# A change to a kernel

A Trainium2 kernel in raw Bass. Each change is traced through the code before it is run; then its result is given, and at the end why.

## The inputs

From the reference program:

~~~python
D_MODEL = 1024
BATCH = 1
SEQ = 1024
DEPTH = 1
GRID_W = 64
CTX_LEN = 256
H_A = 8
KV_A = 2
G_A = H_A // KV_A
DH_A = 64
WINDOW = 128
BLOCK = 128
BAND = BLOCK + 2 * WINDOW
H_B = 8
NOPE_B = 64
ROPE_B = 32
V_B = 64
Q_RANK = 384
KV_RANK = 256
MLA_SCALE = (NOPE_B + ROPE_B) ** -0.5
W_QA = H_A * DH_A
W_KA = KV_A * DH_A
W_VA = KV_A * DH_A
IN_WIDTHS = (W_QA, W_KA, W_VA, Q_RANK, KV_RANK, ROPE_B)
IN_DIM = sum(IN_WIDTHS)
SPLIT_POINTS = tuple(int(v) for v in np.cumsum(IN_WIDTHS)[:-1])
MIX_DIM = H_A * DH_A + H_B * V_B
N_EXPERTS = 16
CAP_FACTOR = 2
D_FF = 512
ROPE_BASE = 10000.0
EPS = 1e-6
CHUNK = 64
GDN_HEADS = 4
GDN_DK = 128
GDN_DV = 128
GDN_CONV = 4
ATT_HEADS = 8
ATT_DH = 64
ATT_BAND = 9
REL_CLIP = 128
D_FF_2 = 2816
FFN_CONV = 3
KEY_A = GDN_HEADS * GDN_DK
VAL_A = GDN_HEADS * GDN_DV
WIDTH_B = ATT_HEADS * ATT_DH
IN_SIZES = (KEY_A, KEY_A, VAL_A, VAL_A, GDN_HEADS, GDN_HEADS,
            WIDTH_B, WIDTH_B, WIDTH_B, D_MODEL, D_MODEL)
D_IN = sum(IN_SIZES)
def setup_inputs(seed=0):
    out = dict(first_inputs(seed))
    for name, value in second_inputs(seed + 1).items():
        if name != "x":
            out[name + "_2"] = value
    return out
def setup_inputs(seed=0):
    import zlib
    import numpy as np
    out = dict(_drawn_inputs(seed))
    spreads = {}
    factors = {'ctx': 2.696,
     'b_mod': 6.66,
     'norm_attn': 8.0,
     'norm_ffn': 6.896,
     'sink': 8.0,
     'q_norm': 8.0,
     'kv_norm': 8.0,
     'w_q_up': 2.856,
     'norm_mix_w_2': 4.714,
     'gdn_norm_w_2': 7.558,
     'norm_ffn_w_2': 13.36,
     'conv_ffn_b_2': 14.256,
     'norm_final_w_2': 7.48,
     'rel_bias_2': 3.419}
    for name, (base, spread) in spreads.items():
        noise = np.random.default_rng([zlib.crc32(name.encode()), seed]).standard_normal(out[name].shape)
        drawn = base * np.exp(spread * noise) if base else spread * noise
        out[name] = __import__('jax').numpy.asarray(drawn.astype(out[name].dtype))
    for name, factor in factors.items():
        out[name] = (out[name] * factor).astype(out[name].dtype)
    return out
~~~

## The kernel

This version passes the check below. Parts that the changes do not touch are left out, as marked.

~~~python
import numpy as np
import concourse.bass as bass
from concourse import mybir
F32 = mybir.dt.float32
BF16 = mybir.dt.bfloat16
U32 = mybir.dt.uint32
I32 = mybir.dt.int32
ALU = mybir.AluOpType
ACT = mybir.ActivationFunctionType
AX = mybir.AxisListType
P = 128
D = 1024
KD = D // P
SEQ, CTX = 1024, 256
NT, NC = SEQ // P, CTX // P
NK = NT + NC
# ... lines 17 to 48 left out
        self.ps = nc.alloc_psum_tensor("banks", [P, 8 * BANK], F32)
# ... lines 50 to 61 left out
    def area(self, name, at, *shape, dtype=F32, parts=P):
        n = int(np.prod(shape)) * (2 if dtype == BF16 else 4) // 4
        assert at + n <= self.words, (name, at, n, self.words)
        return self.nc.alloc_sbuf_tensor_at(name, [parts, *shape], dtype, offset=self.base + 4 * at)
    def bank(self, b, n=BANK):
        return self.ps[:, BANK * b:BANK * b + n]
def transpose_groups(c, name, groups, ident):
    nc = c.nc
    tp, by_act, by_dve = (c.sem(f"{name}_{x}") for x in ("transposed", "out_act", "out_dve"))
    with nc.Block(no_gpsimd_drain=True) as block:
        @block.tensor
        def _(pe):
            for i, (pieces, target, _, _) in enumerate(groups):
                if i >= 8:
                    pe.wait_ge((by_act, by_dve)[i % 2], (i - 8) // 2 + 1)
                for j, piece in enumerate(pieces):
                    m = target.shape[0]
                    last = nc.tensor.transpose(c.ps[0:m, BANK * (i % 8) + P * j:BANK * (i % 8) + P * j + P],
                                               piece, ident[:, :])
                last.then_inc(tp, 1)
        @block.scalar
        def _(act):
            for i in range(0, len(groups), 2):
                pieces, target, scale, shift = groups[i]
                act.wait_ge(tp, i + 1)
                src = c.ps[0:target.shape[0], BANK * (i % 8):BANK * (i % 8) + P * len(pieces)]
                nc.scalar.activation(target, src, ACT.Identity, scale=1.0 if scale is None else scale,
                                     bias=0.0 if shift is None else shift).then_inc(by_act, 1)
        @block.vector
        def _(dve):
            for i in range(1, len(groups), 2):
                pieces, target, scale, shift = groups[i]
                dve.wait_ge(tp, i + 1)
                src = c.ps[0:target.shape[0], BANK * (i % 8):BANK * (i % 8) + P * len(pieces)]
                if shift is not None:
                    ins = nc.vector.tensor_scalar(target, src, scale, shift, ALU.mult, ALU.add)
# ... lines 98 to 104 left out
        last = nc.tensor.matmul(out[32 * (q % 4):32 * (q % 4) + 32, :], silu[:, q, :], w[:, q, :], start=q < 4, stop=q >= 4, skip_group_check=True)
    return last
def first_rows(c, k, d, x, later_x, ring, part):
# ... lines 108 to 112 left out
    with nc.Block(no_gpsimd_drain=True) as block:
# ... lines 114 to 149 left out
        def _(pe):
# ... lines 151 to 161 left out
            for q in range(KD):
                if q == 4:
                    pe.wait_ge(scales, 1)
                for j in range(4):
                    last = nc.tensor.transpose(c.bank(q)[:, P * j:P * j + P], x[:, j, P * q:P * q + P], k.ident[:, :])
# ... lines 167 to 191 left out
def project_in(c, k, d, x, junk, slab, part):
# ... lines 193 to 195 left out
    mm, vec, copied, sq, scaled, sd, rs, link, turn = (c.sem(f"in_{s}") for s in
# ... lines 197 to 213 left out
    with nc.Block(no_gpsimd_drain=True) as block:
# ... lines 215 to 225 left out
        def _(pe):
            def turn(slot):
                for i in (2 * slot, 2 * slot + 1):
                    t0, n, q = groups[i]
                    pe.wait_ge(normed, t0 + n - 4)
                    if i >= 2:
                        pe.wait_ge((by_act, by_dve)[i % 2], i // 2)
                    for j in range(n):
                        last = nc.tensor.transpose(bank_of(i)[:, P * j:P * j + P], x[:, t0 - 4 + j, P * q:P * q + P], k.ident[:, :])
                    last.then_inc(turned, 1)
# ... lines 236 to 255 left out
            for t in range(NK):
# ... lines 257 to 262 left out
                for cut, (i, a, b) in enumerate(cuts):
# ... lines 264 to 273 left out
                    if cut < len(slots.get(t, ())):
                        turn(slots[t][cut])
# ... lines 276 to 282 left out
        def _(dve):
            step = Chain(dve, turn)
# ... lines 285 to 318 left out
            def turned_out(slot):
                i = 2 * slot + 1
                dve.wait_ge(turned, i + 1)
                scale, shift = factors(i)
                nc.vector.tensor_scalar(target(i), bank_of(i), scale, shift, ALU.mult, ALU.add).then_inc(by_dve, 1)
# ... lines 324 to 354 left out
        def _(act):
# ... lines 356 to 363 left out
            def turned_out(slot):
                i = 2 * slot
                act.wait_ge(turned, i + 1)
                scale, shift = factors(i)
                nc.scalar.activation(target(i), bank_of(i), ACT.Identity, scale=scale, bias=shift).then_inc(by_act, 1)
# ... lines 369 to 463 left out
class Pair:
    def __init__(self, q, keys, values, out, masks=(), sink=None, bias=None):
        self.q, self.keys, self.values, self.out = q, keys, values, out
        self.masks, self.sink, self.bias = masks, sink, bias
        self.tiles = len(values[0])
def attend_pairs(c, k, name, pairs, bufs, bias_in=None, before=None):
# ... lines 470 to 473 left out
    prob, probT, col, pre = bufs
# ... lines 475 to 477 left out
    for s, pair in enumerate(pairs):
        mine = []
        for i, a in enumerate(range(0, 2 * pair.tiles, 4)):
# ... lines 481 to 483 left out
            pieces.append((s, a, min(4, 2 * pair.tiles - a), e, by[e]))
        of_pair.append(mine)
    def second(u):
        return 2 * BANK if pairs[u].tiles <= 4 else 2 * BANK - P
# ... lines 488 to 490 left out
    def both(u):
        at = SET * BANK * (u % 2)
        return c.ps[:, at:at + 2 * second(u)].rearrange("p (e m) -> p e m", e=2)[:, :, 0:P * pairs[u].tiles]
# ... lines 494 to 508 left out
    def tile_of(s, i):
        pair = pairs[s]
        return prob[:, s % 3, i // pair.tiles, P * (i % pair.tiles):P * (i % pair.tiles) + P]
    with nc.Block(no_gpsimd_drain=True) as block:
# ... lines 513 to 515 left out
        def _(pe):
            def turn(s, part):
                for g in of_pair[s][part]:
                    _, a, m, _, _ = pieces[g]
                    pe.wait_ge(evened, 2 * s + 1 + (a + m - 1) // pairs[s].tiles)
                    if use_of_piece[g] >= 2:
                        pe.wait_ge(*freed[use_of_piece[g] - 2])
                    for j in range(m):
                        last = nc.tensor.transpose(turn_bank(g, P * m)[:, P * j:P * j + P], tile_of(s, a + j), k.ident[:, :])
                    last.then_inc(turned, 1)
            n_apart = 0
            for s in range(-2, n + 1):
                u = s + 2
                if u < n:
# ... lines 530 to 533 left out
                    for e, a, key in pair.keys:
                        m = key.shape[-1]
                        bank = (e * second(u) + a) // BANK
                        if pair.tiles > 4 and e == 1 and a == 0:
# ... lines 538 to 541 left out
                        if pair.tiles > 4 and e == 0 and a == BANK:
# ... lines 543 to 548 left out
                if 0 <= s < n:
                    turn(s, slice(0, 2))
                if s >= 1:
# ... lines 552 to 559 left out
                    tiles = pairs[v].tiles
                    for j in range(tiles):
                        for e in range(2):
                            last = nc.tensor.matmul(out[64 * e:64 * e + 64, :], pairs[v].values[e][j],
                                             probT[:, v % 2, P * (e * tiles + j):P * (e * tiles + j) + P],
                                             start=j == 0, stop=j == tiles - 1, skip_group_check=True)
                    last.then_inc(mixed, 1)
                if 0 <= s < n:
                    turn(s, slice(2, 3))
# ... lines 569 to 577 left out
        def _(dve):
# ... lines 579 to 586 left out
            for s in range(-2, n + 1):
                u = s + 2
                if u < n:
# ... lines 590 to 597 left out
                    else:
# ... lines 599 to 602 left out
                        m = P * pair.tiles
                        for e in range(2):
                            step.put(nc.vector.tensor_tensor_reduce(out=pre[:, u % 2, e, 0:m], in0=scores(u, e, 0, m), in1=pair.bias[e],
                                                                    scale=1.0, scalar=NEG, op0=ALU.add, op1=ALU.max,
                                                                    accum_out=st[:, 0, e:e + 1]))
                        step.wait()
                        nc.vector.tensor_scalar(st[:, 1, :], st[:, 0, :], -1.0, None, ALU.mult).then_inc(negmax, 1)
                    if u:
                        inverse(u - 1)
                if u == n:
                    inverse(n - 1)
                if s >= 1:
                    v = s - 1
                    dve.wait_ge(mixed, v + 1)
                    nc.vector.tensor_copy(pairs[v].out, product(v)).then_inc(taken, 1)
                if 0 <= s < n:
                    piece_out(dve, s, 1, nc.vector.tensor_copy, out_dve)
        @block.gpsimd
        def _(pool):
            for s, pair in enumerate(pairs):
                m = P * pair.tiles
                pool.wait_ge(inverted, s + 1)
                for e in range(2):
                    nc.gpsimd.tensor_tensor(prob[:, s % 3, e, 0:m], prob[:, s % 3, e, 0:m], col[:, s % 4, 0, e:e + 1].to_broadcast([P, m]),
                                            ALU.mult).then_inc(evened, 1)
        @block.scalar
        def _(act):
            for s in range(-2, n):
                if s >= 0:
                    piece_out(act, s, 0, lambda o, i: nc.scalar.activation(o, i, ACT.Identity), out_act)
                u = s + 2
                if u < n:
                    pair, st = pairs[u], col[:, u % 4]
                    act.wait_ge(negmax, u + 1)
                    if pair.sink is not None:
                        nc.scalar.activation(st[:, 4, :], st[:, 3, :], ACT.Exp).then_inc(sunk, 1)
                    if u >= 3:
                        act.wait_ge(turned, of_pair[u - 3][-1] + 1)
                    m = P * pair.tiles
                    for e in range(2):
                        nc.scalar.activation(prob[:, u % 3, e, 0:m], scores(u, e, 0, m) if pre is None else pre[:, u % 2, e, 0:m],
                                             ACT.Exp, bias=st[:, 1, e:e + 1], accum_out=st[:, 2, e:e + 1]).then_inc(exped, 1)
class Query:
    def __init__(self, q, keys, values, out):
        self.q, self.keys, self.values, self.out = q, keys, values, out
def attend_by_keys(c, k, name, units, bufs, before=None):
    nc = c.nc
    scored, evicted, maxed, turned, negmax, spread, shifted, exped, summed, mixed, totalled, inverted, spread_back, taken = (
        c.sem(f"{name}_{s}") for s in ("scored", "evicted", "maxed", "turned", "negmax", "spread", "shifted", "exped", "summed", "mixed",
# ... lines 652 to 662 stand in the diff
        return prob[:, u % 2, 2 * i:2 * i + 2, :]
    def product(u):
        return c.bank(6 + u % 2)
    with nc.Block(no_gpsimd_drain=True) as block:
        @block.sync
        def _(sp):
            before(sp, scored)
        @block.tensor
        def _(pe):
# ... lines 672 to 688 stand in the diff
                if u:
                    pe.wait_ge(shifted, 5 * u)
                for i in range(4):
                    last = nc.tensor.transpose(c.bank(5)[:, P * i:P * i + P], col[:, u % 2, 0, i:i + 1].to_broadcast([P, P]), k.ident[:, :])
                last.then_inc(spread, 1)
            def mix(u, j):
                pe.wait_ge(exped, 5 * u + j // 2 + 1)
                if j == 0 and u >= 2:
                    pe.wait_ge(taken, u - 1)
                for e in range(2):
                    last = nc.tensor.matmul(product(u)[64 * e:64 * e + 64, 0:QB], units[u].values[e][j], tile(u, j)[:, QB * e:QB * e + QB],
                                            start=j == 0, stop=j == NK - 1, skip_group_check=True)
                last.then_inc(mixed, 1)
            def total(u):
                pe.wait_ge(summed, 5 * u + 5)
                if u == 0:
                    pe.wait_ge(ready, 1)
                for i in range(4):
                    last = nc.tensor.matmul(product(u)[:, QB + i:QB + i + 1], acc[:, u % 2, 0, P * i:P * i + P], k.one[:, :],
                                            start=True, stop=True, skip_group_check=True)
                last.then_inc(totalled, 1)
            def spread_inverse(u):
                pe.wait_ge(inverted, u + 1)
                for j in range(2):
                    for e in range(2):
                        last = nc.tensor.matmul(product(u)[64 * e:64 * e + 64, QB + P * j:QB + P * j + P],
# ... lines 715 to 750 stand in the diff
                    dve.wait_ge(spread, u - 1)
                nc.vector.reduce_max(col[:, u % 2, 0, :], c.bank(4).rearrange("p (i m) -> p i m", i=4), AX.X, negate=True).then_inc(negmax, 1)
# ... lines 753 to 760 stand in the diff
                if u >= 2:
                    dve.wait_ge(spread_back, u - 1)
                nc.vector.reciprocal(col[:, u % 2, 1, :], product(u)[:, QB:QB + 4]).then_inc(inverted, 1)
            def take(u):
                dve.wait_ge(spread_back, u + 1)
                dve.wait_ge(mixed, NK * u + NK)
# ... lines 767 to 785 stand in the diff
                for i in range(1, 5):
                    pool.wait_ge(exped, 5 * u + i + 1)
                    if i == 1:
                        if u >= 2:
                            pool.wait_ge(totalled, u - 1)
                        nc.gpsimd.tensor_tensor(acc[:, u % 2], tiles(u, 0), tiles(u, 1), ALU.add).then_inc(summed, 1)
                    else:
                        pool.wait_ge(summed, 5 * u + i - 1)
                        nc.gpsimd.tensor_tensor(acc[:, u % 2], acc[:, u % 2], tiles(u, i), ALU.add).then_inc(summed, 1)
                pool.wait_ge(summed, 5 * u + 4)
                nc.gpsimd.tensor_tensor(acc[:, u % 2, 0, :], acc[:, u % 2, 0, :], acc[:, u % 2, 1, :], ALU.add).then_inc(summed, 1)
        @block.scalar
        def _(act):
            def evict(u, j):
                g = NK * u + j
                act.wait_ge(scored, g + 1)
                if u >= 2:
                    act.wait_ge(mixed, NK * (u - 2) + j + 1)
                    act.wait_ge(summed, 5 * (u - 2) + max(j // 2, 1))
                nc.scalar.activation(tile(u, j), score_bank(g), ACT.Identity).then_inc(evicted, 1)
# ... lines 806 to 819 stand in the diff
    F = k.F
    x_all, later_x = c.area("x_all", F, 4, D), c.area("x_later", F + 36096, 6, D)
    k.hT = c.area("hT", F + 10240, KD, SEQ)
    k.hcT = c.area("hcT", F + 18432, KD, CTX)
    k.w_in = [c.area(f"w_in{i}", F + 20480 + 4096 * i, KD, n) for i, n in enumerate((512, 512, W_IN - 1024))]
    k.junk = k.tmp
    k.w_in_in = [c.sem(f"w_in_in{i}") for i in range(3)]
    k.w_out_in = [c.kept_sem(f"w_out_in{i}") for i in range(2)]
    k.late_in = c.sem("late_constants_in")
    k.tile_in = [c.kept_sem(f"tile_in{t}") for t in range(NK)]
    k.up_in = {"q": c.sem("w_q_up_in"), "kv": c.sem("w_kv_up_in")}
    first_rows(c, k, d, x_all, later_x, c.area("wmod_ring", F + 32000, 3, KD, BANK), c.area("mod_parts", F + 44288, 4, BANK))
    k.qk_tok = c.area("qk_tok", F, NK, 640)
    k.lat_tok = c.area("lat_tok", F + 33024, NK, 640)
    k.kr_key = c.area("kr_key", F + 6400, NK, ROPE)
    k.v_a = c.area("v_a", F + 6720, NK, 128)
    k.raw = c.area("raw", F + 8000, 2, 928)
    k.lstat = c.area("lstat", F + 9856, 3, NK, 2)
    project_in(c, k, d, later_x, c.area("junk_in", F + 32000, D), c.area("wmod_slab", F + 42240, KD, BANK), c.area("mod_part", F + 46336, BANK))
    k.qT_a = c.area("qT_a", F + 10240, 4, SEQ)
    k.kT_a = c.area("kT_a", F + 14336, NK * P)
    k.cqT = c.area("cqT", F + 20480, KQ, SEQ)
    k.ckvT = c.area("ckvT", F + 23552, KKV, NK * P)
    k.w_q_up = c.area("w_q_up", F + 26112, KQ, 768)
    k.w_kv_up = c.area("w_kv_up", F + 28416, KKV, 1024)
    groups = []
    for t0 in (0, 4):
        for j in range(4):
            groups.append(([k.qk_tok[:, t, P * j:P * j + P] for t in g(t0)], k.qT_a[:, j, P * t0:P * t0 + BANK], DA ** -0.5, None))
        groups.append(([k.qk_tok[:, t, 512:640] for t in g(t0)], k.kT_a[:, CTX + P * t0:CTX + P * t0 + BANK], None, None))
        for q in range(KQ):
            groups.append(([k.lat_tok[:, t, 256 + P * q:256 + P * q + P] for t in g(t0)], k.cqT[:, q, P * t0:P * t0 + BANK],
                           k.q_norm[:, q:q + 1], None))
        for q in range(KKV):
            groups.append(([k.lat_tok[:, t, P * q:P * q + P] for t in g(t0)], k.ckvT[:, q, CTX + P * t0:CTX + P * t0 + BANK],
                           k.kv_norm[:, q:q + 1], None))
    groups.append(([k.qk_tok[:, t, 512:640] for t in (8, 9)], k.kT_a[:, 0:CTX], None, None))
    for q in range(KKV):
        groups.append(([k.lat_tok[:, t, P * q:P * q + P] for t in (8, 9)], k.ckvT[:, q, 0:CTX], k.kv_norm[:, q:q + 1], None))
    transpose_groups(c, "turn_in", groups, k.ident)
    k.OT = c.area("OT", F + 38832, KD, SEQ)
    bufs = (c.area("prob", F + 30464, 3, 2, 5 * P), c.area("probT", F + 34304, 2, 10 * P), c.area("softmax_columns", F + 36864, 4, 5, 2), None)
    def up_weights(sp):
        sp.dma_start(k.w_q_up[:, :, :], d["w_q_up"]).then_inc(k.up_in["q"], 16)
        sp.dma_start(k.w_kv_up[:, :, :], d["w_kv_up"]).then_inc(k.up_in["kv"], 16)
    pairs = []
    for j in range(4):
        for qt in range(NT):
            lo, hi = max(qt - 1, 0), min(qt + 1, NT - 1)
            band = [k.kT_a[64 * e:64 * e + 64, CTX + P * lo:CTX + P * (hi + 1)] for e in range(2)]
            ctx = [k.kT_a[64 * e:64 * e + 64, 0:CTX] for e in range(2)]
            m = P * (hi - lo + 1)
            if m == 3 * P:
                keys = [(0, 2 * BANK // 2, band[0][:, 2 * P:3 * P]), (1, CTX, band[1]), (0, 0, ctx[0]), (1, P, ctx[1][:, P:CTX]),
                        (0, CTX, band[0][:, 0:2 * P]), (1, 0, ctx[1][:, 0:P])]
            else:
                keys = [(0, 0, ctx[0]), (1, 0, ctx[1]), (0, CTX, band[0]), (1, CTX, band[1])]
            masks = []
            for e in range(2):
                if lo < qt:
                    masks.append((e, CTX, k.mask_prev[:, :]))
                if hi > qt:
                    masks.append((e, CTX + P * (hi - lo), k.mask_next[:, :]))
            tiles = [0, 1] + [NC + t for t in range(lo, hi + 1)]
            pairs.append(Pair([k.qT_a[64 * e:64 * e + 64, j, P * qt:P * qt + P] for e in range(2)], keys,
                              [[k.v_a[:, t, 64 * e:64 * e + 64] for t in tiles] for e in range(2)],
                              k.OT[:, j, P * qt:P * qt + P], masks,
                              k.sink[:, :].rearrange("p (e j) -> p j e", e=2)[:, j, :]))
    attend_pairs(c, k, "window", pairs, bufs, before=up_weights)
    k.b_tok = c.area("b_tok", F + 6720, NK, HB, QKB)
    k.qT_b = c.area("qT_b", F + 30464, HB, SEQ, parts=QKB)
    project_up(c, k, d, "q")
    groups = [([k.b_tok[:, t, h, :] for t in g(t0)], k.qT_b[:, h, P * t0:P * t0 + BANK], QKB ** -0.5, None)
              for t0 in (0, 4) for h in range(HB)]
    transpose_groups(c, "turn_qb", groups, k.ident)
    k.v_b = c.area("v_b", F + 14400, NK, 512)
    project_up(c, k, d, "kv")
    k.kT_b = c.area("kT_b", F + 19520, HB, NK * P, parts=QKB)
    groups = [([k.b_tok[:, t, h, :] for t in ts], k.kT_b[:, h, P * ts[0]:P * ts[0] + P * len(ts)], None, None)
# ... lines 899 to 905 stand in the diff
                   k.OT[:, 4 + i, 2 * P * qb:2 * P * qb + 2 * P]) for i in range(HB // 2) for qb in range(NT // 2)]
    k.w_out = [c.area("w_out0", F + 19520, KD, BANK), c.area("w_out1", F + 5120, KD, BANK)]
    def out_weights(sp, scored):
        sp.wait_ge(scored, NK * len(units) // 2)
        sp.dma_start(k.w_out[0][:, :, :], d["w_out"][0]).then_inc(k.w_out_in[0], 16)
    attend_by_keys(c, k, "latent", units, bufs, before=out_weights)
def mix_and_route(c, k, d):
    nc = c.nc
    product, gated, summed, squared, rooted, inverted, normed, turned, h_by_act, h_by_dve, logits = (
        c.sem(f"mix_{s}") for s in ("product", "gated", "summed", "squared", "rooted", "inverted", "normed", "turned", "h_by_act", "h_by_dve",
                                    "logits"))
    shifted, exped, soft, lists, ranked, listed, link = (
        c.sem(f"route_{s}") for s in ("shifted", "exped", "soft", "lists", "ranked", "listed", "link"))
    xn_out, y_out, router_in = [c.sem(f"xn_out{i}") for i in range(4)], c.sem("x1_out"), c.sem("router_in")
    x1, xn, h2T, junk, stat = k.x1, k.xn, k.h2T, k.junk, k.stat
    aff, affT, vals, idxs, idxf, rev, cols, sel = k.route
    wg, wu, wd = k.expert_w
    rated, rows_out = c.sem("route_rated"), c.sem("route_rows_out")
    slab_in, slab_summed, slab_out, gate_made, gate_out = (c.sem(f"gate_f_{s}") for s in ("slab_in", "summed", "copied", "made", "out"))
    NR = CAP // 8
    def rated_rows(t):
        return c.bank(7 - t // 4)[:, BANK // 2 + P * (t % 2):BANK // 2 + P * (t % 2) + P]
    with nc.Block(no_gpsimd_drain=True) as block:
        @block.sync
        def _(sp):
            for t in range(NT):
                sp.dma_start(x1[:, t, :], d["x"][0, P * t:P * t + P, :]).then_inc(k.tile_in[t], 16)
            sp.dma_start(k.w_out[1][:, :, :], d["w_out"][1]).then_inc(k.w_out_in[1], 16)
            sp.dma_start(k.w_router[:, :, :], d["w_router"]).then_inc(router_in, 16)
            sp.dma_start(k.pick16[:, :], d["pick16"]).then_inc(router_in, 16)
            sp.dma_start(wg[0][:, :, :], d["w_gate"][0]).then_inc(k.wg_in[0], 16)
            sp.dma_start(wu[0][:, :, :], d["w_up"][0]).then_inc(k.wg_in[0], 16)
            sp.dma_start(wd[0][:, :, :], d["w_down"][0]).then_inc(k.wd_in[0], 16)
            sp.wait_ge(product, NT)
            sp.dma_start(k.gate_slab[0][:, :, :], d["w_mod"][10]).then_inc(slab_in, 16)
            for t in range(NT):
                sp.wait_ge(normed, t + 1)
                sp.dma_start(k.xn_dram[P * t:P * t + P, :], xn[:, t % 4, :]).then_inc(xn_out[t % 4], 16)
                sp.dma_start(k.y_dram[P * t:P * t + P, :], x1[:, t, :]).then_inc(y_out, 16)
            sp.wait_ge(product, 2 * NT)
            sp.dma_start(k.gate_slab[1][:, :, :], d["w_mod"][11]).then_inc(slab_in, 16)
            sp.dma_start(wg[1][:, :, :], d["w_gate"][1]).then_inc(k.wg_in[1], 16)
            sp.dma_start(wu[1][:, :, :], d["w_up"][1]).then_inc(k.wg_in[1], 16)
            sp.wait_ge(slab_summed, 1)
            sp.dma_start(wd[1][:, :, :], d["w_down"][1]).then_inc(k.wd_in[1], 16)
            sp.wait_ge(slab_summed, 2)
            sp.wait_ge(y_out, 16 * NT)
            sp.dma_start(wg[2][:, :, :], d["w_gate"][2]).then_inc(k.wg_in[2], 16)
            sp.dma_start(wu[2][:, :, :], d["w_up"][2]).then_inc(k.wg_in[2], 16)
# ... lines 955 to 958 left out
        def _(pe):
            def mix(half, t):
                i = NT * half + t
                if i >= 4:
                    pe.wait_ge(gated, i - 3)
                for q in range(KD):
                    last = nc.tensor.matmul(c.bank(i % 4), k.OT[:, q, P * t:P * t + P], k.w_out[half][:, q, :], start=q == 0, stop=q == KD - 1)
                last.then_inc(product, 1)
            def turn(t):
                pe.wait_ge(normed, t + 1)
                if t:
                    pe.wait_ge(h_by_act, t)
                    pe.wait_ge(h_by_dve, t)
                for q in range(KD):
                    last = nc.tensor.transpose(c.ps[:, 4 * BANK + P * q:4 * BANK + P * q + P], xn[:, t % 4, P * q:P * q + P], k.ident[:, :])
                last.then_inc(turned, 1)
# ... lines 975 to 990 left out
            for t in range(NT):
                mix(0, t)
            pe.wait_ge(k.w_out_in[1], 16)
            pe.wait_ge(router_in, 32)
            for t in range(NT + 3):
                if t < NT:
                    mix(1, t)
                if 0 <= t - 3 < NT:
                    pick(t - 3)
                if 0 <= t - 1 < NT:
                    turn(t - 1)
# ... lines 1002 to 1004 left out
            for j in range(4):
                last = nc.tensor.transpose(c.ps[0:32 + NE, 6 * BANK + P * j:6 * BANK + P * j + P], aff[:, j, :], k.ident[:, :])
# ... lines 1007 to 1012 left out
            for i in range(2):
                pe.wait_ge(slab_out, i + 1)
                nc.tensor.matmul(c.bank(2 + i), k.ident[:, :], k.gate_f[:, BANK * i:BANK * i + BANK], start=True, stop=False)
                nc.tensor.matmul(c.bank(2 + i), k.pick_all[:, :], k.gate_part[i][:, :], start=False, stop=True).then_inc(gate_made, 1)
            pe.wait_ge(ranked, 1)
            for i, (at, src) in enumerate(((0, vals), (0, idxf), (32, rev[0]), (32, rev[1]))):
                last = nc.tensor.transpose(c.bank(i // 2)[:, NE * (i % 2):NE * (i % 2) + NE], src[at:at + NE, :], k.ident[at:at + NE, at:at + NE])
                last.then_inc(listed, 1)
        @block.scalar
        def _(act):
# ... lines 1023 to 1030 left out
            def exponents(b):
                act.wait_ge(shifted, b + 1)
                a = aff[:, :, 32 * b:32 * b + NE]
                nc.scalar.activation(a, a, ACT.Exp).then_inc(exped, 1)
# ... lines 1035 to 1039 left out
            for t in range(NT + 1):
# ... lines 1041 to 1051 left out
                if t == 6:
                    exponents(0)
# ... lines 1054 to 1056 left out
            exponents(1)
# ... lines 1058 to 1064 left out
        def _(dve):
            step = Chain(dve, link)
            def mixed(half, t):
                i = NT * half + t
                at = slice(BANK * half, BANK * half + BANK)
                tmp = k.tmp[:, BANK * (i % 2):BANK * (i % 2) + BANK]
                if half == 0:
# ... lines 1072 to 1127 left out
            for r in range(NR):
                top = vals[:, 8 * r:8 * r + 8]
                step(nc.vector.max(top, affT[:, :]))
                step.put(nc.vector.max_index(idxs[:, 8 * r:8 * r + 8], top, affT[:, :]))
                if r < NR - 1:
                    step(nc.vector.match_replace(affT[:, :], top, affT[:, :], -1.0))
# ... lines 1134 to 1147 left out
def experts(c, k, d):
# ... lines 1149 to 1154 left out
    with nc.Block(no_gpsimd_drain=True) as block:
# ... lines 1156 to 1183 left out
        def _(pe):
            def turn_x(e):
# ... lines 1186 to 1189 left out
                for q in range(KD):
                    last = nc.tensor.transpose(c.ps[:, P * q:P * q + P], x[:, e % 4, P * q:P * q + P], k.ident[:, :])
# ... lines 1192 to 1202 left out
            def turn_h(e):
                pe.wait_ge(s["gated"], e + 1)
                for f in range(KF):
                    last = nc.tensor.transpose(c.ps[:, 4 * BANK + P * f:4 * BANK + P * f + P], h[:, P * f:P * f + P], k.ident[:, :])
                last.then_inc(s["h_turned"], 1)
            def down(e):
# ... lines 1209 to 1212 left out
                for half in range(2):
                    for f in range(KF):
                        last = nc.tensor.matmul(c.bank(5 + half), hT[:, f, :], wd[e % 3][:, f, BANK * half:BANK * half + BANK],
# ... lines 1216 to 1249 left out
        def _(dve):
# ... lines 1251 to 1258 left out
            def result(e):
# ... lines 1260 to 1262 left out
                for half in range(2):
                    at = slice(BANK * half, BANK * half + BANK)
                    nc.vector.scalar_tensor_tensor(y[e % 2][:, at], c.bank(5 + half), k.valT[:, e:e + 1], k.gate_f[:, at],
# ... lines 1266 to 1277 left out
def between_blocks(c, k, d, loads, x, xw, junk, stat, hT, w_z, w_ba, ring, ring_in):
# ... lines 1279 to 1283 left out
    with nc.Block(no_gpsimd_drain=True) as block:
# ... lines 1285 to 1371 left out
        def _(pe):
            for g in range(NT // 2):
# ... lines 1374 to 1377 left out
                for q in range(KD):
                    for j in range(2):
                        last = nc.tensor.transpose(turned_at(g, q)[:, P * j:P * j + P], xw[:, 2 * g + j, P * q:P * q + P], k.ident[:, :])
                last.then_inc(turned, 1)
def first_experts(c, k, d):
    nc, F = c.nc, k.F
# ... lines 1384 to 1418 left out
class Filler:
# ... lines 1420 to 1431 left out
    def multiply(self, pe, key):
        nc = self.c.nc
        while self.n < self.points[key]:
            f, half, q = self.n // 16, self.n // 8 % 2, self.n % 8
            u = self.n // 8
            if q == 0:
                if half == 0:
# ... lines 1439 to 1441 left out
            last = nc.tensor.matmul(self.c.bank(6 + half), self.ring[:, f % 2, q, :], self.hT[:, q, BANK * half:BANK * half + BANK],
# ... lines 1443 to 1446 left out
    def copy_out(self, act, key):
        nc = self.c.nc
        while 8 * (self.out + 1) <= self.points[key]:
            u = self.out
            f, half = u // 2, u % 2
            if f >= self.kept:
                to = self.qkT[:, f, BANK * half:BANK * half + BANK]
            else:
                to = self.stage[f % 2][:, BANK * half:BANK * half + BANK]
                if half == 0 and f >= 2:
                    act.wait_ge(self.stored[f % 2], 16 * (f // 2))
            act.wait_ge(self.product, u + 1)
            nc.scalar.activation(to, self.c.bank(6 + half), ACT.Identity, scale=self.k.qb_scale[:, f:f + 1]).then_inc(self.copied, 1)
# ... lines 1460 to 1467 left out
def delta_gate_rows(c, k, d, hT, w_z, w_ba, ba_rows, z, w_v, T, T3):
# ... lines 1469 to 1472 left out
    with nc.Block(no_gpsimd_drain=True) as block:
# ... lines 1474 to 1481 left out
        def _(pe):
            pe.wait_ge(k.w_z_in, 32)
            for t in range(NT):
# ... lines 1485 to 1489 left out
                if t == 1:
                    for half in range(2):
                        for q in range(KD):
                            g = 32 * (q % 4)
                            last = nc.tensor.matmul(c.bank(4 + half)[g:g + 32, :], w_ba[:, q, :], hT[:, q, BANK * half:BANK * half + BANK],
# ... lines 1495 to 1545 left out
        last = 2 * P * (NT * h + NT - 1) + CHUNK
# ... lines 1547 to 1691 left out
def delta_tokens(c, k, d, hT, w_v, v, qv, kT, v_tile, kd, kbg, vb, rows, fill):
    nc = c.nc
    rows_link = c.sem("first_rows_link")
    linear, exped, logged, gated, sums, exponents, scaled = (c.sem(f"gates_{s}") for s in ("linear", "exp", "log", "gate", "sums", "exponents",
# ... lines 1696 to 1704 left out
    with nc.Block(no_gpsimd_drain=True) as block:
# ... lines 1706 to 1714 left out
        def _(pe):
            def turn(t):
                if t >= 2:
                    pe.wait_ge(used, 3 * (t - 1))
                for h in range(GH):
                    nc.tensor.transpose(c.bank(2 + 2 * (t % 2))[:, P * h:P * h + P], kT[:, h, P * t:P * t + P], k.ident[:, :])
                for h in range(GH):
                    i = 2 * P * (NT * h + t) - CHUNK
                    x = flat[:, i:i + P] if i > 0 else v_tile[:, :]
                    last = nc.tensor.transpose(c.bank(3 + 2 * (t % 2))[:, P * h:P * h + P], x, k.ident[:, :])
                last.then_inc(turned, 1)
            for t in range(NT):
# ... lines 1727 to 1731 left out
                if t == 1:
# ... lines 1733 to 1736 left out
                    turn(0)
                elif t >= 2:
                    turn(t - 1)
            turn(NT - 1)
        @block.gpsimd
        def _(pool):
            step = Chain(pool, rows_link)
            pool.wait_ge(exponents, 1)
# ... lines 1745 to 1747 left out
        def _(act):
# ... lines 1749 to 1765 left out
            act.wait_ge(exponents, 1)
# ... lines 1767 to 1771 left out
        def _(dve):
# ... lines 1773 to 1795 left out
            dve.sem_inc(exponents, 1)
# ... lines 1797 to 1819 left out
    def bank(t, b, n=W):
        return c.bank(3 * (t % 2) + b, n)
# ... lines 1822 to 2046 left out
def gated_norm(c, k, o, z, tmp, cols, oaT, loads, fill):
# ... lines 2048 to 2051 left out
    with nc.Block(no_gpsimd_drain=True) as block:
# ... lines 2053 to 2076 left out
        def _(pe):
            for t in range(NT):
                fill.multiply(pe, ("gnorm", t))
            for t in range(NT):
# ... lines 2081 to 2083 left out
                for h in range(GH):
                    last = nc.tensor.transpose(c.bank(t % 4)[:, P * h:P * h + P], o[:, t, h, :], k.ident[:, :])
# ... lines 2086 to 2098 left out
def mix_branches(c, k, d, hT, aT, bT, big, small, S, T, Ta, Tb, part, pr, sig, w_o, x, slot, xn, norm_row, stat, junk, hT3, ffn_w0):
# ... lines 2100 to 2144 left out
    with nc.Block(no_gpsimd_drain=True) as block:
# ... lines 2146 to 2192 left out
        def _(pe):
            def turn(t):
                pe.wait_ge(normed, t + 1)
                if t:
                    pe.wait_ge(by_act, t)
                    pe.wait_ge(by_dve, t)
                for q in range(KD):
                    last = nc.tensor.transpose(c.ps[:, 4 * BANK + P * q:4 * BANK + P * q + P], xn[:, t % 4, P * q:P * q + P], k.ident[:, :])
                last.then_inc(turned, 1)
# ... lines 2202 to 2224 left out
            for i in range(2 * NT):
                half, t = i // NT, i % NT
                if t == 0:
                    pe.wait_ge(w_o_in[half], 16)
# ... lines 2229 to 2233 left out
                for q in range(KD):
                    if i == 0:
                        pe.wait_ge(mixed, q + 1)
                    last = nc.tensor.matmul(c.bank(i % 4), sig[:, q, P * t:P * t + P], w_o[half][:, q, :], start=q == 0, stop=q == KD - 1)
                last.then_inc(product_o, 1)
                if i >= NT + 1:
                    turn(t - 1)
            turn(NT - 1)
# ... lines 2242 to 2271 left out
        def _(dve):
# ... lines 2273 to 2338 left out
            for i in range(2 * NT):
                half, t = i // NT, i % NT
                cols = slice(H * half, H * half + H)
                if half == 0:
# ... lines 2343 to 2345 left out
                if half:
# ... lines 2347 to 2646 left out
def second_block(c, k, d, out):
# ... lines 2648 to 2678 left out
    M = A + 8192
    g4 = lambda t: list(range(t, t + 4))
    top = c.words - NT * D
# ... lines 2682 to 2684 left out
    between_blocks(c, k, d, loads, c.area("x2", top, NT, D), c.area("x2_weighed", top - NT * D, NT, D),
# ... lines 2686 to 2725 left out
    bufs = (c.area("band_prob", M + 8192, 3, 2, 5 * P), c.area("band_probT", M + 21504, 2, 10 * P), c.area("band_cols", M + 24064, 4, 5, 2),
# ... lines 2727 to 2747 left out
    attend_pairs(c, k, "band", pairs, bufs, bias_in=h_in[1], before=gate_weights)
# ... lines 2749 to 2805 left out
def constants(c, k, d):
# ... lines 2807 to 2818 left out
    k.ident, k.ident_bf = loaded("ident", P), loaded("ident_bf", P, dtype=BF16, late=True)
# ... lines 2820 to 2836 left out
    k.F = at[0]
# ... lines 2838 to 2872 left out
def layout(i):
# ... lines 2874 to 2886 left out
    x["ident"] = np.eye(P, dtype=np.float32)
# ... lines 2888 to 2920 left out
~~~

## The check

Each version is built for the chip and then run in the instruction-level simulator with its race detector on. The run must end, and the outputs must be finite and agree with the reference within bounds. A version can fail by a data race, a semaphore race, a deadlock, NaN or inf, wrong values, a read of memory that it has not written, or a refusal by the build. The simulator fills memory that was never written with NaN and refuses most reads of bytes that still belong to an earlier tile.

## Change 1, to the kernel above

~~~diff
--- before.py
+++ after.py
@@ -652,11 +652,11 @@
                                        "totalled", "inverted", "spread_back", "taken"))
     ready, taken_one = c.sem(f"{name}_ones_set"), c.sem(f"{name}_inverse_out")
     prob, acc, top, col = bufs
-    n, QB, LAG = len(units), 2 * P, 14
-    END = NK * n + LAG + 5
-    half = lambda x: x.rearrange("p (e m) -> p e m", e=2)
+    n, QB = len(units), 2 * P
     def score_bank(g):
         return c.bank(g % 4)
+    def highest_upto(g):
+        return (NK - 1) * (g // NK) + g % NK
     def tile(u, j):
         return prob[:, u % 2, j, :]
     def tiles(u, i):
@@ -672,17 +672,17 @@
             def score(u, j):
                 g = NK * u + j
                 if g >= 4:
-                    pe.wait_ge(evicted, g - 3)
+                    pe.wait_ge(maxed, highest_upto(g - 4))
                 for e in range(2):
                     last = nc.tensor.matmul(score_bank(g)[:, QB * e:QB * e + QB], units[u].keys[e][:, P * j:P * j + P], units[u].q[e],
                                             start=True, stop=True, skip_group_check=True)
                 last.then_inc(scored, 1)
             def turn(u):
-                pe.wait_ge(maxed, 5 * u + 5)
+                pe.wait_ge(maxed, (NK - 1) * (u + 1))
                 if u:
                     pe.wait_ge(negmax, u)
                 for i in range(4):
-                    last = nc.tensor.transpose(c.bank(4)[:, P * i:P * i + P], top[:, 0, P * i:P * i + P], k.ident[:, :])
+                    last = nc.tensor.transpose(c.bank(4)[:, P * i:P * i + P], top[:, P * i:P * i + P], k.ident[:, :])
                 last.then_inc(turned, 1)
             def spread_max(u):
                 pe.wait_ge(negmax, u + 1)
@@ -715,36 +715,39 @@
                                                 col[:, u % 2, 1, 2 * e + j:2 * e + j + 1].to_broadcast([P, 64]), k.ident[:, :],
                                                 start=True, stop=True, skip_group_check=True)
                 last.then_inc(spread_back, 1)
-            for g in range(END):
-                u, j = divmod(g, NK)
-                if u < n:
-                    score(u, j)
-                if j == 0 and 1 <= u <= n:
-                    turn(u - 1)
-                if j == 1 and 1 <= u <= n:
-                    spread_max(u - 1)
-                if 0 <= g - LAG < NK * n:
-                    mix(*divmod(g - LAG, NK))
-                v, i = divmod(g - LAG - NK, NK)
-                if i == 1 and 0 <= v < n:
-                    total(v)
-                if i == 3 and 0 <= v < n:
-                    spread_inverse(v)
+            for u in range(n + 2):
+                for j in range(NK):
+                    if u < n:
+                        score(u, j)
+                    if j == 1 and 1 <= u <= n:
+                        turn(u - 1)
+                    if j == 2:
+                        if u >= 2:
+                            for i in range(NK // 2, NK):
+                                mix(u - 2, i)
+                        if 1 <= u <= n:
+                            spread_max(u - 1)
+                    if j == 6 and u >= 2:
+                        total(u - 2)
+                    if j == 7:
+                        if u >= 2:
+                            spread_inverse(u - 2)
+                        if 1 <= u <= n:
+                            for i in range(NK // 2):
+                                mix(u - 1, i)
         @block.vector
         def _(dve):
             nc.vector.memset(k.one[:, :], 1.0).then_inc(ready, 1)
-            def highest(u, i):
-                dve.wait_ge(evicted, NK * u + 2 * i + 2)
-                if i == 1:
+            def highest(u, j):
+                g = NK * u + j
+                dve.wait_ge(evicted, g + 1)
+                if j == 1:
                     if u:
                         dve.wait_ge(turned, u)
-                    nc.vector.tensor_tensor(top[:, :, :], tiles(u, 0), tiles(u, 1), ALU.max).then_inc(maxed, 1)
+                    nc.vector.tensor_tensor(top[:, :], score_bank(g), tile(u, 0), ALU.max).then_inc(maxed, 1)
                 else:
-                    dve.wait_ge(maxed, 5 * u + i - 1)
-                    nc.vector.tensor_tensor(top[:, :, :], top[:, :, :], tiles(u, i), ALU.max).then_inc(maxed, 1)
-                if i == 4:
-                    dve.wait_ge(maxed, 5 * u + 4)
-                    nc.vector.tensor_tensor(top[:, 0, :], top[:, 0, :], top[:, 1, :], ALU.max).then_inc(maxed, 1)
+                    dve.wait_ge(maxed, highest_upto(g - 1))
+                    nc.vector.tensor_tensor(top[:, :], score_bank(g), top[:, :], ALU.max).then_inc(maxed, 1)
             def highest_of(u):
                 dve.wait_ge(turned, u + 1)
                 if u >= 2:
@@ -753,8 +756,8 @@
             def shift(u, i):
                 if i == 0:
                     dve.wait_ge(spread, u + 1)
-                if i < 2:
-                    dve.wait_ge(maxed, 5 * u + 1)
+                if i == 0:
+                    dve.wait_ge(maxed, highest_upto(NK * u + 1))
                 nc.vector.tensor_tensor(tiles(u, i), tiles(u, i), c.bank(5).unsqueeze(1).to_broadcast([P, 2, 2 * QB]), ALU.add).then_inc(shifted, 1)
             def invert(u):
                 dve.wait_ge(totalled, u + 1)
@@ -767,19 +770,20 @@
                 nc.vector.tensor_copy(k.inverse[:, :], product(u)[:, QB:2 * QB]).then_inc(taken_one, 1)
                 dve.wait_ge(taken_one, u + 1)
                 nc.vector.tensor_tensor(units[u].out, product(u)[:, 0:QB], k.inverse[:, :], ALU.mult).then_inc(taken, 1)
-            for g in range(END):
-                u, j = divmod(g, NK)
-                if j == 0 and 1 <= u <= n:
-                    highest_of(u - 1)
-                if 1 <= u <= n and j % 2:
-                    shift(u - 1, j // 2)
-                if u < n and j % 2 and j > 1:
-                    highest(u, j // 2)
-                v, i = divmod(g - LAG - NK, NK)
-                if i == 2 and 0 <= v < n:
-                    invert(v)
-                if i == 4 and 0 <= v < n:
-                    take(v)
+            for u in range(n + 2):
+                for j in range(NK):
+                    if j == 1 and 1 <= u <= n:
+                        highest_of(u - 1)
+                    if j and j % 2 == 0 and 1 <= u <= n:
+                        shift(u - 1, j // 2 - 1)
+                    if j == 9 and 1 <= u <= n:
+                        shift(u - 1, 4)
+                    if u < n and j:
+                        highest(u, j)
+                    if j == 6 and u >= 2:
+                        invert(u - 2)
+                    if j == 8 and u >= 2:
+                        take(u - 2)
         @block.gpsimd
         def _(pool):
             for u in range(n):
@@ -806,14 +810,14 @@
             def exponents(u, i):
                 act.wait_ge(shifted, 5 * u + i + 1)
                 nc.scalar.activation(tiles(u, i), tiles(u, i), ACT.Exp).then_inc(exped, 1)
-            for g in range(END):
-                u, j = divmod(g, NK)
-                if u < n:
-                    evict(u, j)
-                if j % 2 == 0:
-                    v, i = (u - 1, j // 2 - 1) if j else (u - 2, 4)
-                    if 0 <= v < n:
-                        exponents(v, i)
+            for u in range(n + 2):
+                for j in range(NK):
+                    if u < n:
+                        evict(u, j)
+                    if j == 0 and u >= 2:
+                        exponents(u - 2, 4)
+                    if j >= 3 and j % 2 and 1 <= u <= n:
+                        exponents(u - 1, j // 2 - 1)
 def first_attention(c, k, d, upto=99):
     nc = c.nc
     g = lambda t: list(range(t, t + 4))
@@ -899,7 +903,7 @@
               for ts in ([0, 1, 2, 3], [4, 5, 6, 7], [8, 9]) for h in range(HB)]
     transpose_groups(c, "turn_kb", groups, k.ident)
     k.one, k.inverse = c.area("one", F, 1), c.area("inverse", F + 64, 2 * P)
-    bufs = (c.area("prob_b", F + 320, 2, NK, 4 * P), c.area("prob_sums", F + 10560, 2, 2, 4 * P), c.area("highest", F + 12608, 2, 4 * P),
+    bufs = (c.area("prob_b", F + 320, 2, NK, 4 * P), c.area("prob_sums", F + 10560, 2, 2, 4 * P), c.area("highest", F + 12608, 4 * P),
             c.area("softmax_columns_b", F + 8, 2, 2, 4))
     units = [Query([k.qT_b[:, 2 * i + e, 2 * P * qb:2 * P * qb + 2 * P] for e in range(2)], [k.kT_b[:, 2 * i + e, :] for e in range(2)],
                    [[k.v_b[:, t, 64 * (2 * i + e):64 * (2 * i + e) + 64] for t in range(NK)] for e in range(2)],
~~~

### Trace

1. The hunks, in order.
   - Setup: `LAG`, `END` and `half` go. `highest_upto(g)` arrives, a count on `maxed`.
   - PE `score`: the wait on `evicted, g - 3` becomes `maxed, highest_upto(g - 4)`, guarding banks 0 to 3.
   - PE `turn`: it waits for `(NK - 1) * (u + 1)` and reads `top[:, P * i:...]`, now 2-D.
   - PE loop: a two-level loop over u and j, with `mix` in two batches of five.
   - DVE `highest`: one tile per call, reading `score_bank(g)` in PSUM. `shift` waits on `maxed` only at i = 0. The DVE loop is rewritten.
   - ACT loop: `exponents(u - 1, ...)` at odd j from 3, and `exponents(u - 2, 4)` at j = 0.
   - Buffer: "highest" shrinks from `2, 4 * P` to `4 * P`.

2. Constants: NK = 8 + 2 = 10. `units` runs over `HB // 2` = 4 and `NT // 2` = 4, so n = 16. `QB` = 256, and a score tile is 512 fp32 columns, one bank. Banks 0 to 3 hold scores, 4 the turned maxima, 5 the spread maxima, 6 and 7 the products.

3. `highest_upto`: does it count the increments? `highest` is called for j = 1..9, once each, so 9 per unit. After (u, j) the count is 9u + j, and the function gives `9 * (g // 10) + g % 10`. For g = 7 that is 7, for g = 19 it is 18, for g = 159 it is 144. The numbers agree. At j = 0 it gives 9u, the count left by the previous unit, because tile j = 0 makes no increment.

4. Operands: `tensor_tensor(top[:, :], score_bank(g), tile(u, 0), ALU.max)` has one PSUM input and one SBUF input, with fp32 output in SBUF. The Trainium skill's PSUM page allows VectorE at most one tensor input from PSUM, so both forms of `highest` are legal. `top` is `[P, 512]`, matching the bank. Its first write is at j = 1 and does not read `top`, so nothing unwritten is read. The area only shrinks.

5. ACT and DVE both read one score bank. Can they meet there? `dve.wait_ge(evicted, g + 1)` comes after `evict` of that same g, whose increment sits on the activation. That closes DVE against ACT on the bank.

6. PE against DVE on the bank: `score(g)` waits for `maxed` to reach `highest_upto(g - 4)`. For g = 5 it waits for 1, set by `highest(0, 1)`, which read bank 1 after `evict(0, 1)`. For g = 13 it waits for 9, set by `highest(0, 9)` on g = 9, bank 1. For j from 1 to 9 of the earlier tile, both readers are finished.

7. What covers the earlier tile when its j is 0? For g = 4, `pe.wait_ge(maxed, highest_upto(g - 4))` is a wait for 0, met at once. `score(0, 4)` writes `c.bank(0)`. `evict(0, 0)` reads `c.bank(0)` through `nc.scalar.activation(tile(u, j), score_bank(g), ACT.Identity)`. The reader was formerly covered by `evicted` reaching 1; the changed line removes that wait.

8. Could another wait on PE stand in for it? At u = 0 the PE loop runs `score(0, 0)` to `score(0, 3)`, where `if g >= 4` is false. `turn` and `spread_max` need u >= 1; `mix` needs u >= 1 at j = 7 or u >= 2 at j = 2; `total` and `spread_inverse` need u >= 2. PE therefore performs no effective wait before the g = 4 matmuls. ACT waits only for `scored` to reach 1, and nothing tells PE that the activation has ended. PE's program order concerns PE alone. The write and the read of bank 0 are unordered, on the same quadrants.

9. Does it recur? At g = 14 PE waits for `highest_upto(10)` = 9, reached at the end of unit 0. Bank 2 holds g = 10, read by `evict(1, 0)`. PE has also passed `turn(0)` and `spread_max(0)`, which reach back to `highest_of(0)`. On DVE that precedes `highest(1, 1)`, the first DVE instruction to wait for `evicted` 12. So g = 14 is uncovered too.

   At g = 24 PE has issued `mix(0, 5..9)` at j = 2, which waits for `exped` 5. `exponents(0, 4)` follows `evict(2, 0)` on ACT, a strict FIFO engine by the Trainium skill's TensorE page. Later units are thus covered by that route; units 0 and 1 are not.

10. Does a deadlock come before this?
    - u = 1: DVE `highest_of(0)` needs `turned` 1, which PE gives after `score(11)`, itself waiting for `maxed` 7. `shift(0, 0)` needs `spread` 1, given after `score(12)`. PE's `mix(0, 4)` at j = 7 needs `exped` 3, from ACT after `evict(1, 7)`; `score(17)` is issued before the mix, and `shift(0, 2)` comes at DVE j = 6.
    - u = 2: `evict(2, 5)` needs `mixed` 6, from `mix(0, 5)`, which needs `exped` 3, already made; `exped` 5 comes at ACT j = 0, before it. `total(0)` needs `summed` 5, `invert(0)` at j = 6 needs `totalled` 1, and `take(0)` at j = 8 needs `spread_back` 1 and `mixed` 10.
    - Last: u = 17 has no scores; `total(15)`, `invert(15)` and `take(15)` run at j = 6, 7 and 8.

    No cycle appears.

11. Remaining places. `shift(u, 0)` overwrites tile 0 after `maxed` reaches 9u + 1, so `highest(u, 1)` has read it. Later shifts touch tiles no DVE maximum reads any more, since maxima now read PSUM. `highest(u, 1)` overwrites `top` after `turned` reaches u, so PE has read it. `mix(u, 0)` waits for `taken` u - 1 before reusing its product bank. These close.

12. Forecast: the build is expected to accept the kernel, and no hang is seen. The fault met first is the first reuse of bank 0: the g = 4 matmul waits for `maxed` >= 0 while `evict(0, 0)` may still be reading. The missing order holds on every schedule, and the Trainium skill calls a TensorE write beside a ScalarE read of one bank and quadrant a collision. A data race report is expected.

Verdict before the run: it fails with a data race (chance of passing: 4 in 100).

### Result

The version failed with a data race.

~~~text
PsumBankConflict: PSUM bank conflict (core 0): Activation READ(banks) and the earlier PE WRITE(banks) both use PSUM bank 0, partitions 0-31, and nothing orders them: the earlier instruction is PE instruction #1642 and engine Activation is only synchronized with PE instructions through #1634.
Prior Instruction I-4222 :  PE Matmult out=[dt.float32@banks_set+256:[[4096, 128], [1, 256]]] in=[dt.float32@qT_b_3607_set+1024:[[8192, 96], [1, 256]], dt.float32@kT_b_4028_set+1792:[[10240, 96], [1, 128]]] start_tensor_calc=True stop_tensor_calc=True tile_size=(128, 128) tile_position=(0, 0)  update:S[latent_scored]++1
Current Instruction I-6478 : ACT Activation wait:S[latent_scored]>=1 out=[dt.float32@prob_b_4199_set:[[10240, 128], [1, 512]]] in=[dt.float32@banks_set:[[4096, 128], [1, 512]], 0, 1, 0] func=ActivationFunctionType.Identity  update:S[latent_evicted]++1
~~~

## Trying a fix

Steps 7 to 9 found this. PE #1642 is the second matmul of `score(0, 4)` (kT_b offset 1792); the Activation waiting for latent_scored 1 is `evict(0, 0)`. Tile j = 0 makes no `maxed` increment, so PE needs its `evicted` count, in every unit.

~~~diff
--- before.py
+++ after.py
@@ -674,4 +674,6 @@
                 if g >= 4:
                     pe.wait_ge(maxed, highest_upto(g - 4))
+                    if (g - 4) % NK == 0:
+                        pe.wait_ge(evicted, g - 3)
                 for e in range(2):
                     last = nc.tensor.matmul(score_bank(g)[:, QB * e:QB * e + QB], units[u].keys[e][:, P * j:P * j + P], units[u].q[e],
~~~

At g = 4, 14, 24 and so on PE now waits for `evicted` to reach 1, 11, 21, the increment of `evict(u, 0)` itself. Other reuses stay covered by `maxed`, since DVE waits for the same eviction. That eviction needs only `score(u, 0)` and work of earlier blocks, all issued before `score(u, 4)`, so no cycle forms. The remaining risk is a second fault in the rewritten loops, hidden because the run stopped at unit 0. Chance of passing: 90 in 100.

The patched version passed the check.

The pass confirms for the check that `evicted, g - 3` orders the skipped tile's reader; the patched version was not run on a chip. The fault is cured and the change kept. "in every unit" is false: step 9's route through `mix(0, 5..9)` and `exped` 5 covers g = 24 and later units alike, so the wait is needed at g = 4 and 14 and adds no order afterwards.

## Why change 1 failed

The waits that come before a bank's reuse have to cover each of its readers, directly or through other engines. ACT is the only reader of a j = 0 score bank, since the maximum takes `tile(u, 0)` from SBUF; before the change, `evicted, g - 3` protected it. On the chip, a TensorE write beside a ScalarE read in one bank and quadrant raises PSUM_COLLISION and can return wrong data.

The trace in hindsight. Steps 7 and 8 decided it: the g = 4 wait is for 0, and no other PE wait before it is effective. One detail is false: step 10 puts `invert(15)` at j = 7, but `if j == 6 and u >= 2:` calls it at j = 6, as the same step says of `invert(0)`; `spread_inverse(15)` is what runs at j = 7. The finding of no cycle does not rest on it. Step 9's second place, g = 14 against `evict(1, 0)` in bank 2, recounts, but the failing run stopped earlier and did not test it; the patched version waits there for `evicted` 11. Its pass settles for the check the questions of steps 4, 10 and 11 on operands, deadlock and buffer reuse. `HB` and `BANK` are set in left-out lines; the row pitches 10240 and 4096 in the message give 8 and 512, as step 2 takes them.

To carry over. When a buffer's reuse wait moves to a later consumer's semaphore, list the tiles that consumer skips and compute the wait's target for each: a target that can be met before the skipped tile's own reader has finished does not protect that tile, and another wait or chain of waits has to, as the route of step 9 does from g = 24 on.
